# A change to a kernel

A Trainium2 kernel in raw Bass for eight cores. Each change is traced through the code before it is run; then its result is given, and at the end why.

## The inputs

From the reference program:

~~~python
D_MODEL = 1024
BATCH = 2
SEQ = 8192
DEPTH = 1
ATTN_HEADS = 8
HEAD_DIM = 64
ATTN_W = ATTN_HEADS * HEAD_DIM
MOBA_BLOCK = 256
MOBA_TOPK = 3
Q_CHUNK = 64
POOL_GROUPS = 4
POOL_GROUP_W = 128
POOL_W = POOL_GROUPS * POOL_GROUP_W
POOL_WINDOWS = (2, 4, 8, 16)
NUM_BUCKETS = 32
MAX_DISTANCE = 128
D_FF = 2816
CONV_W = 3
EPS = 1e-6
IN_W = 3 * ATTN_W + POOL_W + 2 * D_MODEL
def setup_inputs(seed: int = 0) -> dict:
    key = jax.random.key(seed)
    ks = jax.random.split(key, 20)
    L, D = DEPTH, D_MODEL
    nrm = lambda k, shape, s: jax.random.normal(k, shape, jnp.float32) * s
    return {
        "x": nrm(ks[0], (BATCH, SEQ, D), 1.0),
        "c": nrm(ks[1], (BATCH, D), 1.0),
        "ada_w": nrm(ks[2], (L, D, 6 * D), 0.1 * D ** -0.5),
        "ada_b": nrm(ks[3], (L, 6 * D), 0.02),
        "norm1_g": 1.0 + nrm(ks[4], (L, D), 0.05),
        "w_in": nrm(ks[5], (L, D, IN_W), D ** -0.5),
        "q_norm_g": 1.0 + nrm(ks[6], (L, HEAD_DIM), 0.05),
        "k_norm_g": 1.0 + nrm(ks[7], (L, HEAD_DIM), 0.05),
        "rel_bias": nrm(ks[8], (NUM_BUCKETS, ATTN_HEADS), 0.5),
        "pool_w": nrm(ks[9], (L, POOL_GROUPS, POOL_GROUP_W, POOL_GROUP_W), POOL_GROUP_W ** -0.5),
        "pool_scale": 1.0 + nrm(ks[10], (L, POOL_W), 0.1),
        "w_branch_attn": nrm(ks[11], (L, ATTN_W, D), ATTN_W ** -0.5),
        "w_branch_pool": nrm(ks[12], (L, POOL_W, D), POOL_W ** -0.5),
        "w_out": nrm(ks[13], (L, D, D), D ** -0.5),
        "norm2_g": 1.0 + nrm(ks[14], (L, D), 0.05),
        "w_up": nrm(ks[15], (L, D, 2 * D_FF), D ** -0.5),
        "conv_w": nrm(ks[16], (L, CONV_W, 2 * D_FF), CONV_W ** -0.5),
        "conv_b": nrm(ks[17], (L, 2 * D_FF), 0.02),
        "w_down": nrm(ks[18], (L, D_FF, D), D_FF ** -0.5),
    }
~~~

## The kernel

This version passes the check below. Parts that the changes do not touch are left out, as marked.

~~~python
import numpy as np
import ml_dtypes
from contextlib import ExitStack
import concourse.bass as bass
import concourse.mybir as mybir
from concourse.bass_utils import run_bass_kernel_spmd
F32 = mybir.dt.float32
BF16 = mybir.dt.bfloat16
AF = mybir.ActivationFunctionType
ALU = mybir.AluOpType
AX = mybir.AxisListType
NEG = -30000.0
# ... lines 13 to 17 left out
def build_nc():
# ... lines 19 to 56 left out
    SGS = nc.dram_tensor("SGS", [16, 128, QT], BF16, kind="Internal").ap()
# ... lines 58 to 61 left out
    with st:
        arena = st.enter_context(nc.sbuf_tensor("arena", [128, ARENA_KB * 256], F32))
        psum = st.enter_context(nc.psum_tensor("psum", [128, 4096], F32))
        a16 = arena.bitcast(BF16)
        ps16 = psum.bitcast(BF16)
        class Alloc:
# ... lines 68 to 70 left out
            def __call__(self, shape, dt, parts=128):
# ... lines 72 to 75 left out
                off = self.off
                self.off += (n * esz + 63) // 64 * 64
                assert self.off <= self.limit, (self.off, self.limit)
                base = arena if dt == F32 else a16
                v = base[0:parts, off // esz: off // esz + n]
# ... lines 81 to 85 left out
        def sem(name):
            return st.enter_context(nc.semaphore(name))
        def bank(i, n=512, parts=128, off=0):
            return psum[0:parts, i * 512 + off: i * 512 + off + n]
# ... lines 90 to 96 stand in the diff
        gk256 = G([1], F32)
        hflag = G([16], F32)
        onesb = G([2], BF16)
        negh = G([8], F32)
        kmeanT = G([8, 32], BF16)
        cT = G([8], F32)
        cact = G([8], F32)
        ada1c = G([16], F32)
        g1c = G([8], F32)
        mod1c = G([16], F32)
        G1c = G([8], F32)
        mod2c = G([32], F32)
        ada2c = G([32], F32)
        g2c = G([8], F32)
        G2c = G([8], F32)
        GM = Alloc(2.5, 26.5)
        gA = GM([17, 32], F32)
        gB = GM([17, 32], F32)
        gE = GM([17, 32], F32)
        Mf = GM([17, 96], BF16)
# ... lines 117 to 122 stand in the diff
        aacc0 = Alloc(26.5, 34.5)([2048], F32)
        T0 = Alloc(44.5, 129)
        Wqp = T0([8, 1024], BF16)
        Wkv = T0([8, 1024], BF16)
# ... lines 127 to 134 left out
        Kst = [T0([4, 512], BF16) for _ in range(2)]
        T1a = Alloc(129, 184)
        adaw = [T1a([2048], F32) for _ in range(6)]
# ... lines 138 to 146 left out
        sgst = T1c([16, 256], BF16)
# ... lines 148 to 151 left out
        TK = Alloc(205, 206)
        kms = TK([4, 32], F32)
        kmp = TK([4, 32], BF16)
# ... lines 155 to 224 left out
        win_v = win_d.rearrange("(k p) c -> p k c", p=128)
        adaw_v = adaw_d.rearrange("(k p) c -> k p c", p=128)
        KS_v = KS.rearrange("(hp two) d t -> (two d) hp t", two=2)
        QS_v = QS.rearrange("(hp two) d t -> (two d) hp t", two=2)
        VS_v = VS.rearrange("h p x -> p h x")
        SGS_v = SGS.rearrange("g p t -> p g t")
        wup_v = wup_d.rearrange("(k p) c -> p k c", p=128)
        wd_v = wdown_d.rearrange("(k p) c -> p k c", p=128)
        xoT_v = xoT_d.rearrange("(k p) t -> p k t", p=128)
        X1S_v = X1S.rearrange("(k p) t -> p k t", p=128)
        order = list(range(16)) + [64, 65] + list(range(16, 64))
        NPOS = len(order)
        own = lambda wt: wt < 64 and wt % 8 >= 6
        RING = (1, 2, 5, 3)
        gate_step = []
        waiting = []
        for pos in range(NPOS):
            if pos >= 1:
                wt = order[pos - 1]
                if wt < 56 and wt % 8 == 7:
                    waiting += [(wt // 8, gt) for gt in range(0, 16, 2)]
# ... lines 246 to 249 left out
        gate_tail = waiting + [(7, gt) for gt in range(0, 16, 2)]
        nsq_s, nsum_s, nrs0_s, nrs_s, kn_s = (sem(n) for n in ("norm_sq", "norm_sum", "norm_rs0", "norm_rs", "norm_done"))
        v_s, p_s, sg_s = (sem(n) for n in ("v_done", "p_done", "sg_done"))
        grp, last_grp = {}, {}
        freed = []
        norm_no, v_no, p_no, sg_no = {}, {}, {}, {}
# ... lines 256 to 269 left out
        for pos, wt in enumerate(order):
# ... lines 271 to 282 left out
        for pos in range(NPOS + 2):
            if pos >= 2 and order[pos - 2] < 64:
                ct_no["k", pos - 2] = len(ct_no)
            if 1 <= pos <= NPOS and (own(order[pos - 1]) or order[pos - 1] >= 64):
                ct_no["q", pos - 1] = len(ct_no)
        cT_in, g1c_in, ada1c_in, gk_in, gq_in, hflag_in = (sem(n) for n in ("cT_in", "g1c_in", "ada1c_in", "gk_in", "gq_in", "hflag_in"))
        adaw_in = [sem("adaw_in_then_x1_out%d" % i) for i in range(8)]
        Wkv_in = [sem("Wkv_in%d" % i) for i in range(2)]
        Wqp_in = [sem("Wqp_in%d" % i) for i in range(2)]
        Wg_in = [sem("Wg_in%d" % i) for i in range(4)]
        xt_in = [sem("xt_in%d" % i) for i in range(4)]
        const_s, idsel_s, ident_s, cact_s = (sem(n) for n in ("const", "idsel", "ident", "cact"))
        mod0_s, modmm_s, mod1_s, gq_s = (sem(n) for n in ("mod_acc", "mod_mm", "mod_cols", "gq"))
        xsq_s, xrs0_s, xrs_s, hb_s, tr_s, hT_s, hTh_s = (
            sem(n) for n in ("x_sq", "x_rs0", "x_rs", "x_scaled", "h_tr", "hT_done", "hTh_done"))
        mm_s, ctmm_s, ct_s = (sem(n) for n in ("proj_mm", "kq_tr", "kq_copied"))
        vst_out = [sem("vst_out%d" % i) for i in range(2)]
# ... lines 300 to 306 stand in the diff
                return hTs[pos % 2]
            return hTg[(wt // 8) % 2][:, :, (wt % 8 - 6) * 128:(wt % 8 - 5) * 128]
        has_q = lambda pos: own(order[pos]) or order[pos] >= 64
        tr_bank = lambda pos: 0 if pos % 2 == 0 else 7
        def sync_x(e, pos):
            wt = order[pos]
# ... lines 313 to 337 stand in the diff
                    wt = order[pos - 1]
# ... lines 339 to 341 left out
                if 2 <= pos <= NPOS + 1:
                    wt = order[pos - 2]
                    if wt < 64 and wt % 8 == 7:
                        sl = wt // 8
                        e.wait_ge(ct_s, ct_no["q", pos - 2] + 1)
                        e.dma_start(out=QS_v[:, :, sl * 256:(sl + 1) * 256], in_=Qst[sl % 2]).then_inc(qst_out[sl % 2], 16)
                    if wt == 65:
                        e.wait_ge(ct_s, ct_no["q", pos - 2] + 1)
                        e.dma_start(out=QS_v[:, :, 2048:2064], in_=Qsth).then_inc(qsth_out, 16)
                if pos >= 3:
                    wt = order[pos - 3]
                    if wt < 64 and wt % 4 == 3:
                        e.wait_ge(ct_s, ct_no["k", pos - 3] + 1)
                        e.dma_start(out=KS_v[:, :, (wt - 3) * 128:(wt + 1) * 128], in_=Kst[(wt // 4) % 2]).then_inc(kst_out[(wt // 4) % 2], 16)
                if 1 <= pos <= NPOS:
                    for sl, gt in gate_step[pos - 1]:
# ... lines 358 to 374 stand in the diff
            e.wait_ge(hb_s, pos + 1)
            if pos >= 2:
                e.wait_ge(hT_s, pos - 1)
            for k in range(8):
                tr = e.transpose(bank16(tr_bank(pos))[:, k * 128:(k + 1) * 128], hb[pos % 3][:, k * 128:(k + 1) * 128], ident_bf)
            tr.then_inc(tr_s, 1)
# ... lines 381 to 383 left out
        def tensor_gates(e, sl, gt):
            gi = grp["g", (sl, gt)]
            zb = RING[gi % 4]
            tensor_free(e, gi)
            if sl == 8:
# ... lines 389 to 392 left out
            else:
                for u in range(2):
                    for k in range(8):
                        mm = e.matmul(bank(zb, 256, off=u * 256), lhsT=Wg[:, k, (gt + u) * 128:(gt + u + 1) * 128], rhs=hTg[sl % 2][:, k, :],
                                      start=k == 0, stop=k == 7)
            mm.then_inc(mm_s, 1)
        def tensor_proj(e, kind, pos, W, col):
            gi = grp[kind, pos]
            zb = RING[gi % 4]
# ... lines 402 to 406 left out
        def tensor_tr_kq(e, kind, pos):
            n = ct_no[kind, pos]
            src = knp[pos % 3] if kind == "k" else qnp[pos % 2]
            e.wait_ge(kn_s, norm_no[kind, pos] + 1)
# ... lines 411 to 427 stand in the diff
                if pos < NPOS:
                    wt = order[pos]
                    e.wait_ge(hT_s, pos + 1)
                    if wt < 64:
                        if pos == 0:
                            e.wait_ge(Wkv_in[0], 16)
                        tensor_proj(e, "k", pos, Wkv, 0)
                        if pos == 0:
                            e.wait_ge(Wkv_in[1], 16)
                        tensor_proj(e, "v", pos, Wkv, 512)
# ... lines 438 to 445 left out
                if pos < NPOS:
                    for sl, gt in gate_step[pos]:
                        if sl == 0 and gt % 4 == 0:
                            e.wait_ge(Wg_in[gt // 4], 16)
# ... lines 450 to 455 left out
        def scalar_mod(e):
            e.wait_ge(cT_in, 16)
            e.activation(out=cact, in_=cT, func=AF.Silu).then_inc(cact_s, 1)
# ... lines 459 to 468 left out
        def scalar_nsq(e, kind, pos):
# ... lines 470 to 474 left out
            e.activation(out=sq[ni % 2], in_=bank(RING[gi % 4]), func=AF.Square).then_inc(nsq_s, 1)
        def scalar_v(e, pos):
# ... lines 477 to 482 left out
            e.copy(Vst[gv].rearrange("p h (t d) -> p h t d", d=64)[:, :, tlv, :],
                   bank(RING[gi % 4]).rearrange("p (h d) -> p h d", d=64)).then_inc(v_s, 1)
        def scalar_p(e, pos):
            wt = order[pos]
# ... lines 487 to 489 left out
            e.copy(dst, bank(RING[gi % 4])).then_inc(p_s, 1)
        def scalar_kT(e, pos):
            wt = order[pos]
            gk_, tlk = (wt // 4) % 2, wt % 4
# ... lines 494 to 500 stand in the diff
            e.wait_ge(ctmm_s, ct_no["q", pos] + 1)
            if wt < 64:
                sl, tl = wt // 8, wt % 8 - 6
                if tl == 0 and sl >= 2:
                    e.wait_ge(qst_out[sl % 2], 16 * (sl // 2))
                e.activation(out=Qst[sl % 2][:, :, tl * 128:(tl + 1) * 128], in_=bank16(4, 512).rearrange("p (h t) -> p h t", t=128),
                             func=AF.Copy, scale=gqcol).then_inc(ct_s, 1)
            else:
                g = wt - 64
                for hp in range(4):
                    a = e.activation(out=Qsth[:, hp, g * 8:(g + 1) * 8].rearrange("p (i c) -> p i c", c=2),
                                     in_=bank16(4)[:, hp * 128:(hp + 1) * 128].rearrange("p (i r) -> p i r", r=32)[:, :, 30:32],
                                     func=AF.Copy, scale=gqcol)
                a.then_inc(ct_s, 1)
        def scalar_gates(e, sl, gt):
            gi = grp["g", (sl, gt)]
            zb = RING[gi % 4]
            e.wait_ge(mm_s, gi + 1)
# ... lines 519 to 526 stand in the diff
                scalar_xsq(e, pos)
            e.wait_ge(gq_s, 2)
            for pos in range(NPOS + 2):
                if pos + 4 < NPOS:
                    scalar_xsq(e, pos + 4)
                if pos < NPOS:
                    if order[pos] < 64:
# ... lines 534 to 538 left out
                if pos >= 2 and order[pos - 2] < 64:
                    scalar_kT(e, pos - 2)
                if pos < NPOS:
                    for sl, gt in gate_step[pos]:
                        scalar_gates(e, sl, gt)
                if 1 <= pos <= NPOS and has_q(pos - 1):
                    scalar_qT(e, pos - 1)
        def scalar_gate_tail(e):
            for sl, gt in gate_tail:
                scalar_gates(e, sl, gt)
        def vector_mod(e):
# ... lines 550 to 571 stand in the diff
            e.wait_ge(mod1_s, 1)
            e.scalar_tensor_tensor(out=G1c, in0=mod1c[:, 8:16], scalar=1.0, in1=g1c, op0=ALU.add, op1=ALU.mult).then_inc(mod1_s, 1)
            e.wait_ge(mod1_s, 2)
        def vector_xscale(e, pos):
            sm = small[:, (pos % 8) * 4:(pos % 8) * 4 + 4]
            e.wait_ge(xrs_s, pos + 1)
            if pos >= 3:
                e.wait_ge(tr_s, pos - 2)
            e.tensor_scalar(out=hb[pos % 3], in0=xt[pos % 4], scalar1=sm[:, 2:3], scalar2=None, op0=ALU.mult).then_inc(hb_s, 1)
        def vector_hT(e, pos):
            wt = order[pos]
            e.wait_ge(tr_s, pos + 1)
            if not own(wt):
                if pos >= 2:
                    e.wait_ge(mm_s, last_grp[pos - 2] + 1)
                if pos in (18, 19):
                    e.wait_ge(hTh_s, pos - 17)
            elif wt >= 16:
                e.wait_ge(mm_s, grp["g", (wt // 8 - 2, 14)] + 1)
            dst = hT_of(pos)
            for k in range(8):
                v = e.tensor_scalar(out=dst[:, k, :], in0=bank16(tr_bank(pos))[:, k * 128:(k + 1) * 128], scalar1=G1c[:, k:k + 1], scalar2=mod1c[:, k:k + 1],
                                    op0=ALU.mult, op1=ALU.add)
            v.then_inc(hT_s, 1)
        def vector_nsum(e, kind, pos):
# ... lines 597 to 599 left out
            e.tensor_reduce(out=sm, in_=sq[ni % 2].rearrange("p (h d) -> p h d", d=64), axis=AX.X, op=ALU.add).then_inc(nsum_s, 1)
        def vector_nmul(e, kind, pos):
# ... lines 602 to 608 left out
            if before:
                e.wait_ge(ctmm_s, ct_no[kind, before[-1]] + 1)
            e.tensor_tensor(out=dst.rearrange("p (h d) -> p h d", d=64), in0=bank(RING[gi % 4]).rearrange("p (h d) -> p h d", d=64),
                            in1=sm.unsqueeze(2).to_broadcast([128, 8, 64]), op=ALU.mult).then_inc(kn_s, 1)
# ... lines 613 to 627 stand in the diff
                if wt >= 64:
                    g = wt - 64
# ... lines 630 to 634 left out
                    if has_q(pos):
                        vector_nmul(e, "k", pos)
# ... lines 637 to 650 stand in the diff
                e.dma_start(out=Wg[:, :, i * 512:(i + 1) * 512], in_=win_v[:, :, 2048 + i * 512:2560 + i * 512]).then_inc(Wg_in[i], 16)
        def gpsimd_xrs(e, pos):
            sm = small[:, (pos % 8) * 4:(pos % 8) * 4 + 4]
            e.wait_ge(xsq_s, pos + 1)
            e.tensor_scalar(out=sm[:, 2:3], in0=sm[:, 0:1], scalar1=1.0 / 1024.0, scalar2=EPS, op0=ALU.mult, op1=ALU.add).then_inc(xrs0_s, 1)
            e.wait_ge(xrs0_s, pos + 1)
            e.tensor_tensor(out=sm[:, 2:3], in0=sm[:, 2:3], in1=negh[:, 0:1], op=ALU.pow).then_inc(xrs_s, 1)
        def gpsimd_nrs(e, kind, pos):
# ... lines 659 to 662 left out
            e.tensor_scalar(out=b, in0=a, scalar1=1.0 / 64.0, scalar2=EPS, op0=ALU.mult, op1=ALU.add).then_inc(nrs0_s, 1)
# ... lines 664 to 673 left out
        n_norm, n_ct, n_grp, n_sg = len(norm_no), len(ct_no), len(freed), len(sg_no)
# ... lines 675 to 708 left out
        ROW_HEADS = (2, 3, 4, 5)
        ADA_PE = {33: 0, 35: 1}
# ... lines 711 to 718 stand in the diff
        tab_in = [sem("%s_in" % n) for n in ("validb", "notown", "traw", "cmask", "rb31")]
        ada_in = [sem("ada_in%d" % i) for i in range(2)]
# ... lines 721 to 732 left out
        def sync_ada(e, h, k):
# ... lines 734 to 738 left out
            e.dma_start(out=ada2[k % 2], in_=adaw_v[k, :, ADA[h] * 1024:(ADA[h] + 1) * 1024]).then_inc(ada_in[k % 2], 16)
# ... lines 740 to 747 left out
        def sync_attention(e):
            e.wait_ge(kmp_s, 1)
            kmT4 = kmeanT[0:64].rearrange("p (hp two) b -> p hp two b", two=2)
            e.dma_start(out=kmT4[:, :, 0, :], in_=kmp[0:64]).then_inc(kmt_in, 16)
            e.dma_start(out=kmT4[:, :, 1, :], in_=kmp[64:128]).then_inc(kmt_in, 16)
# ... lines 753 to 756 left out
            e.wait_ge(qsth_out, 16)
            e.wait_ge(hb_s, NPOS)
            sync_head(e, 0)
            e.wait_ge(ctmm_s, n_ct)
            for i, (dst, src) in enumerate(((validb, validb_d), (notown, notown_d), (Tnear, traw_d), (cmask, cmask_d), (rb31, rb31_d))):
# ... lines 762 to 768 stand in the diff
                if p == 3 and h < 7:
                    sync_head(e, h + 1)
# ... lines 771 to 791 left out
        def gpsimd_ada(e, h, k):
            i = h - 1
            e.wait_ge(ada_in[k % 2], 16 * (4 * i + k // 2 + 1))
            if k == 0:
                if i:
                    e.wait_ge(adamm_s, 2 * i)
                e.tensor_scalar(out=aacc, in0=ada2[0], scalar1=cact[:, 0:1], scalar2=None, op0=ALU.mult).then_inc(ada_s, 1)
            else:
                e.wait_ge(ada_s, 8 * i + k)
                e.tensor_scalar(out=adat, in0=ada2[k % 2], scalar1=cact[:, k:k + 1], scalar2=None, op0=ALU.mult).then_inc(adat_s, 1)
                e.wait_ge(adat_s, 7 * i + k)
                e.tensor_tensor(out=aacc, in0=aacc, in1=adat, op=ALU.add).then_inc(ada_s, 1)
        def gpsimd_attention(e):
            e.wait_ge(mm_s, last_grp[NPOS - 1] + 1)
            e.wait_ge(ctmm_s, n_ct)
            gpsimd_const(e, 0)
# ... lines 808 to 814 stand in the diff
            for h in range(1, 8):
# ... lines 816 to 819 left out
        def tensor_gate1(e, h, part, zb):
            hb_ = h % 2
            if part == "a":
                e.wait_ge(qa_in[hb_], 16 * (h // 2 + 1))
                if h == 0:
                    e.wait_ge(qz_s, 3)
                    e.wait_ge(kmt_in, 32)
                elif h == 1:
                    e.wait_ge(qz_s, 5)
            else:
                e.wait_ge(gv_s, GOPS * h + 1)
            for ti in (range(16) if part == "a" else (16,)):
                mm = e.matmul(bank(zb, 32, off=ti % 16 * 32), lhsT=Qaug[hb_][0:96, ti * 128:(ti + 1) * 128], rhs=kmeanT[0:96, h, :], start=True, stop=True)
            mm.then_inc(gate1_s, 1)
        def tensor_gateT(e, h, part, zb):
            e.wait_ge(gv_s, GOPS * h + 13 + "abc".index(part))
            for ti in {"a": range(8), "b": range(8, 16), "c": (16,)}[part]:
                tr = e.transpose(ps16[0:96, zb * 1024 + ti % 8 * 128:zb * 1024 + ti % 8 * 128 + 128], Mf[:, ti, :], ident_bf)
            tr.then_inc(gateT_s, 1)
        def tensor_scores(e, it):
# ... lines 840 to 843 left out
            if it["p"] == 0:
                e.wait_ge(gv_s, GOPS * (h + 1))
# ... lines 846 to 854 left out
            for i, (s, n, kind, slot, first, last) in enumerate(it["units"]):
                for ktl in range(2):
                    kt = 2 * n + ktl
# ... lines 858 to 864 left out
        def tensor_slot_free(e, h, slot):
            if slot >= 2:
                e.wait_ge(fin_s, slot - 1)
            if slot % 9 == 5 and h < 7:
                e.wait_ge(gv_s, GOPS * (h + 1) + 2)
# ... lines 870 to 910 left out
        def tensor_between(e, h, p):
# ... lines 912 to 920 left out
                    tensor_gateT(e, h + 1, part[1], out_bank(9 * h + 7))
            if h in ROW_HEADS and p in ADA_PE:
                tensor_ada(e, h, ADA_PE[p])
        def tensor_attention(e):
            e.wait_ge(km1_s, 1)
            tensor_gate1(e, 0, "a", 6)
            tensor_gate1(e, 0, "b", 7)
            tensor_gate_tail(e)
            e.wait_ge(sg_s, n_sg)
            e.wait_ge(ct_s, n_ct)
            e.wait_ge(hT_s, NPOS)
# ... lines 932 to 940 left out
                tensor_between(e, it["h"], it["p"])
# ... lines 942 to 950 stand in the diff
            e.wait_ge(kn_s, n_norm)
            e.wait_ge(vst_out[0], 128)
            e.wait_ge(vst_out[1], 128)
            for it in items:
# ... lines 955 to 962 left out
                e.activation(out=pf[:, lo:n], in_=psum[:, sp * 1536 + lo:sp * 1536 + n], func=AF.Exp).then_inc(ex_s, 1)
        gmb = gm.unsqueeze(2).to_broadcast([128, 17, 32])
        def vector_gate(e, h, op, zb):
            if op in (0, 1):
                e.wait_ge(gate1_s, 2 * h + op + 1)
                if h == 0 and op == 0:
                    e.wait_ge(tab_in[0], 16)
                    e.wait_ge(hb_s, NPOS)
            elif op < 13:
                e.wait_ge(gv_s, GOPS * h + op)
            else:
                e.wait_ge(gateT_s, 3 * h + op - 12)
                if h == 1:
                    e.wait_ge(qz_s, 5)
            if op == 0:
                g = e.tensor_tensor(out=gA[:, 0:16], in0=bank(zb).rearrange("p (t n) -> p t n", n=32), in1=validb[:, 0:16], op=ALU.add)
            elif op == 1:
                g = e.tensor_tensor(out=gA[:, 16], in0=bank(zb, 32), in1=validb[:, 16], op=ALU.add)
            elif op in (2, 5, 8):
                g = e.tensor_reduce(out=gm, in_=gA if op == 2 else gB, axis=AX.X, op=ALU.max)
            elif op in (3, 6):
                g = e.tensor_tensor(out=gE, in0=gA if op == 3 else gB, in1=gmb, op=ALU.is_equal)
            elif op in (4, 7):
                g = e.scalar_tensor_tensor(out=gB, in0=gE, scalar=-2e30, in1=gA if op == 4 else gB, op0=ALU.mult, op1=ALU.add)
            elif op == 9:
                g = e.tensor_scalar(out=gm, in0=gm, scalar1=-1e29, scalar2=None, op0=ALU.max)
            elif op == 10:
                g = e.tensor_tensor(out=gE, in0=gA, in1=gmb, op=ALU.is_ge)
            elif op == 11:
                g = e.tensor_scalar(out=gE, in0=gE, scalar1=1.0, scalar2=-NEG, op0=ALU.subtract, op1=ALU.mult)
            elif op == 12:
                if h == 0:
                    e.wait_ge(tab_in[1], 16)
                    e.wait_ge(qz_s, 3)
                elif h >= 2:
                    e.wait_ge(gateT_s, 3 * h)
                g = e.tensor_tensor(out=Mf[:, :, 64:96], in0=gE, in1=notown, op=ALU.mult)
            else:
                c0, n = ((0, 1024), (1024, 1024), (2048, 128))[op - 13]
                g = e.tensor_copy(Qaug[h % 2][64:96, c0:c0 + n], ps16[64:96, zb * 1024:zb * 1024 + n])
            g.then_inc(gv_s, 1)
        def vector_fin(e, h, slot, oc, nq):
# ... lines 1005 to 1010 left out
            e.tensor_tensor(out=attnT[lo:lo + 64, h // 2, oc:oc + nq], in0=o[lo:lo + 64], in1=R[lo:lo + 64, 0:nq], op=ALU.mult).then_inc(fin_s, 1)
# ... lines 1012 to 1025 left out
        def vector_bias(e, it):
            h, sp = it["h"], it["sp"]
            if it["kind"] == "halo":
# ... lines 1029 to 1031 left out
                e.tensor_tensor(out=sf, in0=sf, in1=tn, op=ALU.add).then_inc(bias_s, 1)
                return
            for i, (s, n, kind, slot, first, last) in enumerate(it["units"]):
                bk = 3 * sp + i
                if kind == "own":
                    e.wait_ge(qk_s, it["unit0"] + i + 1)
                    e.tensor_tensor(out=bank(bk, 384, off=128), in0=bank(bk, 384, off=128), in1=Tnear[:, h, 0:384], op=ALU.add).then_inc(bias_s, 1)
                elif kind == "adj":
                    e.wait_ge(qk_s, it["unit0"] + i + 1)
                    e.tensor_tensor(out=bank(bk, 128, off=256), in0=bank(bk, 128, off=256), in1=Tnear[:, h, 256:384], op=ALU.add).then_inc(bias_s, 1)
        def vector_mod_row(e, h, c):
            i = h - 2
            e.wait_ge(adamm_s, 2 * i + c + 1)
            if i and c == 0:
# ... lines 1046 to 1054 stand in the diff
            for i in (2, 3, 4):
                e.wait_ge(tab_in[i], 16)
            for h in range(8):
                e.scalar_tensor_tensor(out=Tnear[:, h, :], in0=Tnear[:, h, :], scalar=rb31[:, h:h + 1], in1=cmask, op0=ALU.subtract, op1=ALU.add).then_inc(tn_s, 1)
            for op in range(13, 16):
                vector_gate(e, 0, op, op - 13)
            e.wait_ge(tn_s, 8)
            behind, n_pvslot = [], 0
            for it in items:
# ... lines 1064 to 1068 left out
                if h < 7:
                    for op in GATE_DVE.get(p, ()):
                        vector_gate(e, h + 1, op, out_bank(9 * h + (5 if op < 2 else 7)))
# ... lines 1072 to 1080 left out
        for ci in (2, 3):
# ... lines 1082 to 1086 left out
        after = {}
        for ci in range(3):
# ... lines 1089 to 1092 left out
        after[25] = [("ssq", 4, 0)]
# ... lines 1094 to 1101 left out
        for kind, ci, x in mseq + [("ssq", 3, 0), ("rb", 3, 0)] + [("h2", 3, ct) for ct in range(8)]:
# ... lines 1103 to 1121 left out
        last_h2 = {0: (0, 7), 1: (1, 7), 2: (2, 7), 4: (4, 0), 3: (3, 7)}
        n_rb = sorted(rb_no, key=lambda c: rb_no[c])
        Wba_in, Wbp_in, poolw_in, Wout_in = (sem(n) for n in ("Wba_in", "Wbp_in", "poolw_in", "Wout_in"))
        ptab_in = sem("ptab_in")
        sgc_in = [sem("sgc_in%d" % i) for i in range(3)]
        xT_in = [sem("xT_in%d" % i) for i in range(8)]
        xTh_in = sem("xTh_in")
        x1_out = adaw_in
        plmm_s, plcp_s, brmm_s, brd_s, mg_s = (sem(n) for n in ("pool_mm", "pool_cp", "br_mm", "br_gated", "merged"))
        omm_s, x1_s, sq_s, eps_s, rs_s, hi_s, hl_s, rb_s, h2f_s, h2T_s, mod2_s = (
            sem(n) for n in ("out_mm", "x1", "x1_sq", "x1_eps", "x1_rs", "rs_hi", "rs_hilo", "rs_bcast", "h2_scaled", "h2T", "mod2"))
# ... lines 1133 to 1136 left out
        def sync_merge_tables(e):
            e.wait_ge(pv_s, head_end[6])
            for i, (dst, src) in enumerate(((Am, amat_d), (AH, ah_d), (AHH, ahh_d), (pscale, pscale_d))):
                e.dma_start(out=dst, in_=src).then_inc(ptab_in, 16)
            e.wait_ge(gv_s, 8 * GOPS)
# ... lines 1142 to 1154 left out
            e.dma_start(out=sgc[b % 3][:, 0, 0:n], in_=SGS[mt, :, tok0:tok0 + n]).then_inc(sgc_in[b % 3], 16)
            e.dma_start(out=sgc[b % 3][:, 1, 0:n], in_=SGS[8 + mt, :, tok0:tok0 + n]).then_inc(sgc_in[b % 3], 16)
# ... lines 1157 to 1163 stand in the diff
            branches = [(ci, x) for kind, ci, x in mseq if kind == "branch"]
            e.wait_ge(sgsh_out, 16)
# ... lines 1166 to 1172 left out
            e.dma_start(out=xTh, in_=xhT_d.rearrange("(k p) t -> p k t", p=128)).then_inc(xTh_in, 16)
# ... lines 1174 to 1181 left out
        def sync_x1(e, ci, p):
            e.wait_ge(x1_s, x1_no[ci, 2 * p + 1] + 1)
            e.dma_start(out=X1S_v[:, 2 * p:2 * p + 2, ci * 512:(ci + 1) * 512], in_=xT[ci % 2][:, 2 * p:2 * p + 2, :]).then_inc(x1_out[4 * (ci % 2) + p], 16)
        def tensor_pone(e, ci, g):
# ... lines 1186 to 1188 left out
            for tl in range(4):
# ... lines 1190 to 1194 left out
                else:
                    sl = ti // 2
# ... lines 1197 to 1284 left out
        def scalar_h2(e, ci, ct):
            n = h2_no[ci, ct]
            e.wait_ge(h2f_s, n + 1)
            e.activation(out=h2T[:, ct, 2 * ci:2 * ci + 2, 2:258], in_=h2f[n % 2].rearrange("p (s t) -> p s t", t=256), func=AF.Identity,
                         bias=mod2c[:, 8 + ct:9 + ct]).then_inc(h2T_s, 1)
        def scalar_merge(e):
            for kind, ci, x in mseq:
                if kind == "pone":
# ... lines 1293 to 1297 left out
                    e.copy(pooledT[x], bank(pl_bank(ci, x))).then_inc(plcp_s, 1)
# ... lines 1299 to 1305 left out
                elif kind == "phalo":
                    e.wait_ge(plmm_s, pl_no["pone", 4, 0] + 1)
                    e.wait_ge(plmm_s, pl_no["ptwo", 0, 0] + 1)
                    e.copy(pooledT[0][:, 0:64], bank(1, 64)).then_inc(plcp_s, 1)
# ... lines 1310 to 1317 left out
        def vector_mod2(e):
# ... lines 1319 to 1321 left out
            e.tensor_tensor(out=mod2c, in0=mod2c, in1=ada2c, op=ALU.add).then_inc(mod2_s, 1)
            e.wait_ge(mod2_s, 1)
            e.scalar_tensor_tensor(out=G2c, in0=mod2c[:, 16:24], scalar=1.0, in1=g2c, op0=ALU.add, op1=ALU.mult).then_inc(mod2_s, 1)
            e.wait_ge(mod2_s, 2)
        def vector_eps(e, ci):
# ... lines 1327 to 1331 left out
            e.tensor_scalar(out=rsm[0:p, 0:w], in0=bank(o_bank("ssq", ci, 0), w, p), scalar1=1.0 / 1024.0, scalar2=EPS, op0=ALU.mult, op1=ALU.add).then_inc(eps_s, 1)
# ... lines 1333 to 1341 left out
        def vector_h2(e, ci, ct):
# ... lines 1343 to 1346 left out
            if ci < 4:
                e.scalar_tensor_tensor(out=h2f[n % 2], in0=xT[ci % 2][:, ct, :], scalar=G2c[:, ct:ct + 1], in1=bank(0), op0=ALU.mult, op1=ALU.mult).then_inc(h2f_s, 1)
# ... lines 1349 to 1358 left out
        def vector_merge(e):
            vector_mod2(e)
            for kind, ci, x in mseq:
                if kind == "branch":
# ... lines 1363 to 1368 left out
                    e.tensor_tensor(out=t1[b % 2][:, 0:n], in0=bank(2 + b % 2, n), in1=sgc[b % 3][:, 0, 0:n], op=ALU.mult).then_inc(brd_s, 1)
                    e.tensor_tensor(out=t2[b % 2][:, 0:n], in0=bank(4 + b % 2, n), in1=sgc[b % 3][:, 1, 0:n], op=ALU.mult).then_inc(brd_s, 1)
                elif kind == "out":
                    n = br_cols(ci)[0]
                    xs_ = xbuf(ci)[:, x, :]
                    e.wait_ge(omm_s, o_no["out", ci, x] + 1)
                    if x % 2 == 0:
                        e.wait_ge(*((xTh_in, 16) if ci == 4 else (xT_in[4 * (ci % 2) + x // 2], 16 * (ci // 2 + 1))))
                    e.scalar_tensor_tensor(out=xs_, in0=bank(o_bank("out", ci, x), n), scalar=mod2c[:, x:x + 1], in1=xs_, op0=ALU.mult, op1=ALU.add).then_inc(x1_s, 1)
                elif kind == "ssq":
                    vector_eps(e, ci)
                elif kind == "rb":
# ... lines 1381 to 1390 left out
        def gpsimd_merge(e):
            for kind, ci, x in mseq:
                if kind == "branch":
# ... lines 1394 to 1399 left out
                    e.tensor_tensor(out=mv[:, x, :], in0=t1[b % 2][:, 0:n], in1=t2[b % 2][:, 0:n], op=ALU.add).then_inc(mg_s, 1)
# ... lines 1401 to 1424 left out
        def gpsimd_channel(e):
            e.wait_ge(brmm_s, len(br_no))
            for fp in range(3):
                gpsimd_wup(e, fp)
# ... lines 1429 to 1435 stand in the diff
                e.dma_start(out=Wd_row(fp), in_=wd_v[:, fp, :]).then_inc(Wd_in, 16)
                e.wait_ge(silu_s, fp + 1)
                e.wait_ge(c2_s, half_end[fp, 1] + 1)
                e.tensor_tensor(out=mT[:, fp, :].rearrange("p (s t) -> p s t", t=256), in0=sgu, in1=ub[1], op=ALU.mult).then_inc(mT_s, 1)
        def sync_channel(e):
            e.wait_ge(brmm_s, len(br_no))
# ... lines 1442 to 1448 stand in the diff
            for n in range(32):
                e.wait_ge(dx_s, n + 1)
                c, ct = n // 8, n % 8
                e.dma_start(out=out_d[ct * 128:(ct + 1) * 128, c * 512:(c + 1) * 512], in_=ot[n % 4]).then_inc(out_out[n % 4], 16)
# ... lines 1453 to 1456 left out
        def sync_x1l(e, n):
            c, ct = n // 8, n % 8
            e.dma_start(out=x1l[n % 4], in_=X1S_v[:, ct, c * 512:(c + 1) * 512]).then_inc(x1l_in[n % 4], 16)
# ... lines 1460 to 1496 left out
        def tensor_down(e, n, rows):
            c, ct = n // 8, n % 8
            for i in rows:
                if n == 0 and i == 20:
                    e.wait_ge(mT_s, 21)
                mm = e.matmul(bank(n % 4), lhsT=Wd_row(i)[:, ct * 128:(ct + 1) * 128], rhs=mT[:, i, c * 512:(c + 1) * 512], start=i == 0, stop=i == 21)
            if 21 in rows:
                mm.then_inc(dmm_s, 1)
        def scalar_step(e, j):
# ... lines 1506 to 1512 left out
            if which == 1 and st_ == (3 if fp == 0 else 1):
# ... lines 1514 to 1520 stand in the diff
            for j in range(6):
                scalar_step(e, j)
                for ct in ((), (), (0, 1), (2, 3), (4, 5), (6, 7))[j]:
                    scalar_h2(e, 3, ct)
            for j in range(6, n_steps):
                scalar_step(e, j)
        def vector_step(e, j):
# ... lines 1528 to 1531 left out
            e.scalar_tensor_tensor(out=us, in0=up_banks(j, 1), scalar=convw[:, 1, f:f + 1], in1=us, op0=ALU.mult, op1=ALU.add).then_inc(c1_s, 1)
            e.wait_ge(c1_s, j + 1)
            e.scalar_tensor_tensor(out=us, in0=up_banks(j, 0), scalar=convw[:, 0, f:f + 1], in1=us, op0=ALU.mult, op1=ALU.add).then_inc(c2_s, 1)
        def vector_channel(e):
# ... lines 1536 to 1545 left out
            for n in range(32):
# ... lines 1547 to 1550 left out
                e.scalar_tensor_tensor(out=ot[n % 4], in0=bank(n % 4), scalar=mod2c[:, 24 + n % 8:25 + n % 8], in1=x1l[n % 4], op0=ALU.mult, op1=ALU.add).then_inc(dx_s, 1)
# ... lines 1552 to 1711 left out
~~~

## The check

Each version is built for the chip and then run in the instruction-level simulator with its race detector on. The run must end, and the outputs must be finite and agree with the reference within bounds. A version can fail by a data race, a semaphore race, a deadlock, NaN or inf, wrong values, a read of memory that it has not written, or a refusal by the build. The simulator fills memory that was never written with NaN and refuses most reads of bytes that still belong to an earlier tile.

## Change 1, to the kernel above

~~~diff
--- before.py
+++ after.py
@@ -90,7 +90,8 @@
         def bank16(i, n=1024, parts=128):
             return ps16[0:parts, i * 1024: i * 1024 + n]
         G = Alloc(0, 2.5)
-        ident_bf = G([128], BF16)
+        idones = G([130], BF16)
+        ident_bf = idones[:, 0:128]
         onesm = G([128], F32)
         gkcol = G([1], F32)
         gqcol = G([1], F32)
@@ -117,6 +118,7 @@
         validb = GM([17, 32], F32)
         notown = GM([17, 32], BF16)
         gm = GM([17], F32)
+        ksum = GM([4, 64], F32)
         PA = Alloc(26.5, 44.5)
         p_own = PA([NOWN, 512], BF16)
         p_halo = PA([2, 512], BF16)
@@ -300,7 +302,8 @@
         kst_out = [sem("kst_out%d" % i) for i in range(2)]
         qst_out = [sem("qst_out%d" % i) for i in range(2)]
         k1_in = [sem("onehot_in%d" % i) for i in range(2)]
-        qsth_out, sgs_out, sgsh_out = sem("qsth_out"), sem("sgs_out"), sem("sgsh_out")
+        qsth_out, sgsh_out = sem("qsth_out"), sem("sgsh_out")
+        sgs_out = [sem("sgs_out%d" % i) for i in range(2)]
         def hT_of(pos):
             wt = order[pos]
             if not own(wt):
@@ -313,25 +316,29 @@
             if pos >= 4:
                 e.wait_ge(hb_s, pos - 3)
             e.dma_start(out=xt[pos % 4], in_=xw_v[wt] if wt < 64 else xh_d[wt - 64]).then_inc(xt_in[pos % 4], 16)
+        def sync_gates(e, sl, half):
+            e.wait_ge(sg_s, sg_no[sl, 8 * half + 6] + 1)
+            e.dma_start(out=SGS_v[:, 8 * half:8 * half + 8, sl * 256:(sl + 1) * 256], in_=sgst[:, 8 * half:8 * half + 8]).then_inc(sgs_out[half], 16)
         def sync_proj(e):
             e.dma_start(out=cT, in_=cT_d).then_inc(cT_in, 16)
-            for kt in range(8):
-                e.dma_start(out=adaw[kt], in_=adaw_v[kt, :, 0:2048]).then_inc(adaw_in[kt], 16)
-                if kt == 1:
+            for i in range(16):
+                half, kt = i // 8, i % 8
+                e.dma_start(out=adaw[kt][:, half * 1024:(half + 1) * 1024], in_=adaw_v[kt, :, half * 1024:(half + 1) * 1024]).then_inc(adaw_in[kt], 16)
+                if i == 2:
                     e.dma_start(out=g1c, in_=g1c_d).then_inc(g1c_in, 16)
                     e.dma_start(out=ada1c, in_=ada1c_d).then_inc(ada1c_in, 16)
                     e.dma_start(out=gkcol, in_=gkcol_d).then_inc(gk_in, 16)
                     e.dma_start(out=gqcol, in_=gqcol_d).then_inc(gq_in, 16)
                     e.dma_start(out=hflag, in_=hflag_d).then_inc(hflag_in, 16)
-                if kt >= 4:
-                    sync_x(e, kt - 4)
-            for pos in range(4, 7):
+                if i in (8, 14, 15):
+                    sync_x(e, (8, 14, 15).index(i))
+            for pos in range(3, 7):
                 sync_x(e, pos)
             for pos in range(NPOS + 3):
                 if pos + 7 < NPOS:
                     sync_x(e, pos + 7)
                 if pos == 2:
-                    e.wait_ge(mod0_s, 8)
+                    e.wait_ge(mod0_s, 16)
                     e.wait_ge(ident_s, 1)
                     e.dma_start(out=Kaug0[64:96], in_=onehot_d).then_inc(k1_in[0], 16)
                 if 1 <= pos <= NPOS:
@@ -358,17 +365,15 @@
                         if sl == 8:
                             e.wait_ge(sg_s, sg_no[8, 0] + 1)
                             e.dma_start(out=SGS_v[:, :, 2048:2064], in_=sgsh).then_inc(sgsh_out, 16)
-                        elif gt == 14:
-                            e.wait_ge(sg_s, sg_no[sl, 14] + 1)
-                            e.dma_start(out=SGS_v[:, :, sl * 256:(sl + 1) * 256], in_=sgst).then_inc(sgs_out, 16)
+                        elif gt % 8 == 6:
+                            sync_gates(e, sl, gt // 8)
         def sync_gate_tail(e):
             for sl, gt in gate_tail:
-                if gt == 14:
-                    e.wait_ge(sg_s, sg_no[sl, 14] + 1)
-                    e.dma_start(out=SGS_v[:, :, sl * 256:(sl + 1) * 256], in_=sgst).then_inc(sgs_out, 16)
-        def tensor_mod(e):
-            e.wait_ge(mod0_s, 8)
-            for ct in range(16):
+                if gt % 8 == 6:
+                    sync_gates(e, sl, gt // 8)
+        def tensor_mod(e, half):
+            e.wait_ge(mod0_s, 8 * half + 8)
+            for ct in range(8 * half, 8 * half + 8):
                 mm = e.matmul(bank(5, 1, off=ct), lhsT=aacc0[:, ct * 128:(ct + 1) * 128], rhs=onesm[:, 0:1], start=True, stop=True)
             mm.then_inc(modmm_s, 1)
         def tensor_tr_h(e, pos):
@@ -411,17 +416,18 @@
             if n >= 1:
                 e.wait_ge(ct_s, n)
             if kind == "k":
-                wt = order[pos]
                 for hp in range(4):
-                    e.matmul(psum[:, 6 * 512 + hp * 64 + wt: 6 * 512 + hp * 64 + wt + 1], lhsT=src[:, hp * 128:(hp + 1) * 128], rhs=onesb[:, 0:1],
-                             start=True, stop=True)
-            for hp in range(4):
-                tr = e.transpose(bank16(4)[:, hp * 128:(hp + 1) * 128], src[:, hp * 128:(hp + 1) * 128], ident_bf)
+                    tr = e.matmul(bank(4 + hp // 2 * 2, 129, off=hp % 2 * 129), lhsT=src[:, hp * 128:(hp + 1) * 128], rhs=idones[:, 0:129],
+                                  start=True, stop=True)
+            else:
+                for hp in range(4):
+                    tr = e.transpose(bank16(4)[:, hp * 128:(hp + 1) * 128], src[:, hp * 128:(hp + 1) * 128], ident_bf)
             tr.then_inc(ctmm_s, 1)
         def tensor_projections(e):
             e.wait_ge(ident_s, 1)
+            tensor_mod(e, 0)
             tensor_tr_h(e, 0)
-            tensor_mod(e)
+            tensor_mod(e, 1)
             for pos in range(NPOS + 2):
                 if pos + 1 < NPOS:
                     tensor_tr_h(e, pos + 1)
@@ -494,7 +500,9 @@
             e.wait_ge(ctmm_s, ct_no["k", pos] + 1)
             if tlk == 0 and wt >= 8:
                 e.wait_ge(kst_out[gk_], 16 * (wt // 8))
-            e.activation(out=Kst[gk_][:, :, tlk * 128:(tlk + 1) * 128], in_=bank16(4, 512).rearrange("p (h t) -> p h t", t=128),
+            kv = psum[:, 4 * 512:8 * 512].rearrange("p (b x) -> p b x", b=2)[:, :, 0:258].rearrange("p b (two t) -> p b two t", t=129)
+            e.copy(ksum[:, :, wt].rearrange("p (b two) -> p b two", two=2), kv[:, :, :, 128])
+            e.activation(out=Kst[gk_][:, :, tlk * 128:(tlk + 1) * 128].rearrange("p (b two) t -> p b two t", two=2), in_=kv[:, :, :, 0:128],
                          func=AF.Copy, scale=gkcol).then_inc(ct_s, 1)
         def scalar_qT(e, pos):
             wt = order[pos]
@@ -519,8 +527,8 @@
             if sl == 8:
                 e.activation(out=sgsh, in_=bank(zb, 256).rearrange("p (g t) -> p g t", t=16), func=AF.Sigmoid).then_inc(sg_s, 1)
                 return
-            if gt == 0 and sl >= 1:
-                e.wait_ge(sgs_out, 16 * sl)
+            if gt % 8 == 0 and sl >= 1:
+                e.wait_ge(sgs_out[gt // 8], 16 * sl)
             e.activation(out=sgst[:, gt:gt + 2, :], in_=bank(zb).rearrange("p (u t) -> p u t", t=256), func=AF.Sigmoid).then_inc(sg_s, 1)
         def scalar_projections(e):
             for pos in range(4):
@@ -550,22 +558,26 @@
             e.memset(onesm, 1.0).then_inc(const_s, 1)
             e.memset(identf, 1.0).then_inc(const_s, 1)
             e.memset(onesb, 1.0).then_inc(const_s, 1)
+            e.memset(idones[:, 128:130], 1.0).then_inc(const_s, 1)
             e.memset(negh, -0.5).then_inc(const_s, 1)
             e.memset(kmeanT[64:96], 0.0).then_inc(const_s, 1)
             e.wait_ge(idsel_s, 1)
             e.tensor_copy(ident_bf, identf).then_inc(ident_s, 1)
             e.wait_ge(cact_s, 1)
-            for kt in range(8):
-                e.wait_ge(adaw_in[kt], 16)
+            for i in range(16):
+                half, kt = i // 8, i % 8
+                ac, aw = aacc0[:, half * 1024:(half + 1) * 1024], adaw[kt][:, half * 1024:(half + 1) * 1024]
+                e.wait_ge(adaw_in[kt], 16 * half + 16)
                 if kt == 0:
-                    e.tensor_scalar(out=aacc0, in0=adaw[0], scalar1=cact[:, 0:1], scalar2=None, op0=ALU.mult).then_inc(mod0_s, 1)
+                    e.tensor_scalar(out=ac, in0=aw, scalar1=cact[:, 0:1], scalar2=None, op0=ALU.mult).then_inc(mod0_s, 1)
                 else:
-                    e.wait_ge(mod0_s, kt)
-                    e.scalar_tensor_tensor(out=aacc0, in0=adaw[kt], scalar=cact[:, kt:kt + 1], in1=aacc0, op0=ALU.mult, op1=ALU.add).then_inc(mod0_s, 1)
-                if kt >= 6:
-                    vector_xscale(e, kt - 6)
+                    e.wait_ge(mod0_s, i)
+                    e.scalar_tensor_tensor(out=ac, in0=aw, scalar=cact[:, kt:kt + 1], in1=ac, op0=ALU.mult, op1=ALU.add).then_inc(mod0_s, 1)
+                if i == 14:
+                    vector_xscale(e, 0)
+            vector_xscale(e, 1)
             vector_xscale(e, 2)
-            e.wait_ge(modmm_s, 1)
+            e.wait_ge(modmm_s, 2)
             e.wait_ge(ada1c_in, 16)
             e.wait_ge(g1c_in, 16)
             e.tensor_tensor(out=mod1c, in0=bank(5, 16), in1=ada1c, op=ALU.add).then_inc(mod1_s, 1)
@@ -613,15 +625,15 @@
         def vector_projections(e):
             vector_hT(e, 0)
             for pos in range(NPOS + 1):
+                if pos + 1 < NPOS:
+                    vector_hT(e, pos + 1)
+                if pos + 3 < NPOS:
+                    vector_xscale(e, pos + 3)
                 if pos >= 1:
                     if has_q(pos - 1):
                         vector_nmul(e, "q", pos - 1)
                     else:
                         vector_nmul(e, "k", pos - 1)
-                if pos + 1 < NPOS:
-                    vector_hT(e, pos + 1)
-                if pos + 3 < NPOS:
-                    vector_xscale(e, pos + 3)
                 if pos == NPOS:
                     continue
                 wt = order[pos]
@@ -637,14 +649,17 @@
                 if has_q(pos):
                     vector_nsum(e, "q", pos)
         def gpsimd_mod(e):
-            for i in range(2):
-                e.dma_start(out=Wkv[:, :, i * 512:(i + 1) * 512], in_=win_v[:, :, 512 + i * 512:1024 + i * 512]).then_inc(Wkv_in[i], 16)
-            e.wait_ge(const_s, 5)
+            e.wait_ge(const_s, 6)
             e.affine_select(out=identf, in_=identf, pattern=[[-1, 128]], compare_op=ALU.is_equal, fill=0.0, base=0,
                             channel_multiplier=1).then_inc(idsel_s, 1)
-            for pos in range(4):
+            e.wait_ge(mod0_s, 9)
+            e.dma_start(out=Wkv[:, :, 0:512], in_=win_v[:, :, 512:1024]).then_inc(Wkv_in[0], 16)
+            gpsimd_xrs(e, 0)
+            e.wait_ge(mod0_s, 14)
+            e.dma_start(out=Wkv[:, :, 512:1024], in_=win_v[:, :, 1024:1536]).then_inc(Wkv_in[1], 16)
+            for pos in range(1, 4):
                 gpsimd_xrs(e, pos)
-            e.wait_ge(mod0_s, 8)
+            e.wait_ge(mod0_s, 16)
             e.dma_start(out=Wqp[:, :, 0:512], in_=win_v[:, :, 0:512]).then_inc(Wqp_in[0], 16)
             e.dma_start(out=Wqp[:, :, 512:1024], in_=win_v[:, :, 1536:2048]).then_inc(Wqp_in[1], 16)
             for i in range(4):
@@ -711,8 +726,8 @@
         ADA_DVE = {33: 0, 37: 1}
         qk_s, bias_s, ex_s, pv_s, pvslot_s, rden_s, fin_s = (
             sem(n) for n in ("scores", "biased", "exp_done", "pv_done", "slot_summed", "rden", "attn_done"))
-        gate1_s, gv_s, gateT_s, km0_s, km1_s, kmp_s, kmt_in = (
-            sem(n) for n in ("gate_mm", "gate_dve", "gate_tr", "kms0", "kms1", "kmp", "kmt_in"))
+        gate1_s, gv_s, gateT_s, km1_s, kmp_s, kmt_in = (
+            sem(n) for n in ("gate_mm", "gate_dve", "gate_tr", "kms", "kmp", "kmt_in"))
         qa_in = [sem("qa_in%d" % i) for i in range(2)]
         ka_in = [sem("ka_in%d" % i) for i in range(2)]
         vld_in, vaug_s, v1_s, qz_s, tn_s = (sem(n) for n in ("vld_in", "vaug", "vones", "qzero", "tnear"))
@@ -762,7 +777,8 @@
                 e.dma_start(out=dst, in_=src).then_inc(tab_in[i], 16)
             sync_gate_tail(e)
             e.wait_ge(mm_s, n_grp)
-            e.wait_ge(sgs_out, 128)
+            e.wait_ge(sgs_out[0], 128)
+            e.wait_ge(sgs_out[1], 128)
             e.dma_start(out=Kaug1[64:96], in_=onehot_d).then_inc(k1_in[1], 16)
             for it in items:
                 h, p = it["h"], it["p"]
@@ -808,7 +824,8 @@
             e.memset(Mf, 0.0).then_inc(qz_s, 1)
             gpsimd_vaug(e, 0)
             e.wait_ge(mm_s, n_grp)
-            e.wait_ge(sgs_out, 128)
+            e.wait_ge(sgs_out[0], 128)
+            e.wait_ge(sgs_out[1], 128)
             e.wait_ge(vst_out[0], 128)
             e.wait_ge(vst_out[1], 128)
             gpsimd_const(e, 1)
@@ -942,9 +959,6 @@
             for it in behind:
                 tensor_pv(e, it)
         def scalar_kmean(e):
-            ksv = psum[:, 6 * 512: 6 * 512 + 256].rearrange("p (h b two) -> p h b two", h=4, two=2)
-            e.wait_ge(ctmm_s, n_ct)
-            e.copy(kms, ksv[:, :, :, 0]).then_inc(km0_s, 1)
             e.wait_ge(km1_s, 1)
             e.activation(out=kmp, in_=kms, func=AF.Copy, scale=gk256).then_inc(kmp_s, 1)
         def scalar_attention(e):
@@ -1046,9 +1060,9 @@
                 e.wait_ge(mods_out, 16 * i)
             e.tensor_copy(modrow[0:1, c * 512:(c + 1) * 512], bank(out_bank(9 * h + 6), parts=1)).then_inc(arow_s, 1)
         def vector_kmean(e):
-            ksv = psum[:, 6 * 512: 6 * 512 + 256].rearrange("p (h b two) -> p h b two", h=4, two=2)
-            e.wait_ge(km0_s, 1)
-            e.tensor_tensor(out=kms, in0=kms, in1=ksv[:, :, :, 1], op=ALU.add).then_inc(km1_s, 1)
+            ksv = ksum.rearrange("p h (b two) -> p h b two", two=2)
+            e.wait_ge(ct_s, n_ct)
+            e.tensor_tensor(out=kms, in0=ksv[:, :, :, 0], in1=ksv[:, :, :, 1], op=ALU.add).then_inc(km1_s, 1)
         def vector_attention(e):
             for op in range(13):
                 vector_gate(e, 0, op, 6 if op == 0 else 7)
@@ -1157,7 +1171,7 @@
         def sync_xT(e, ci, p):
             q = 4 * (ci % 2) + p
             if ci >= 2:
-                e.wait_ge(x1_out[q], 32)
+                e.wait_ge(x1_out[q], 48)
                 e.wait_ge(h2f_s, h2_no[ci - 2, 2 * p + 1] + 1)
             e.dma_start(out=xT[ci % 2][:, 2 * p:2 * p + 2, :], in_=xoT_v[:, 2 * p:2 * p + 2, ci * 512:(ci + 1) * 512]).then_inc(xT_in[q], 16)
         def sync_merge(e):
@@ -1429,7 +1443,7 @@
             gpsimd_rs(e, 3)
             e.wait_ge(h2T_s, len(h2_no))
             for i in range(8):
-                e.wait_ge(x1_out[i], 48)
+                e.wait_ge(x1_out[i], 64)
             for fp in range(22):
                 if fp >= 1 and fp + 2 < 22:
                     gpsimd_wup(e, fp + 2)
@@ -1442,7 +1456,7 @@
             e.dma_start(out=convw, in_=convw_d).then_inc(conv_in, 16)
             e.dma_start(out=convb, in_=convb_d).then_inc(conv_in, 16)
             for i in range(8):
-                e.wait_ge(x1_out[i], 48)
+                e.wait_ge(x1_out[i], 64)
             e.wait_ge(mT_s, 22)
             for n in range(4):
                 sync_x1l(e, n)
@@ -1514,7 +1528,7 @@
                 e.wait_ge(c2_s, half_end[fp, 0] + 1)
                 if fp == 0:
                     for i in range(4):
-                        e.wait_ge(x1_out[i], 48)
+                        e.wait_ge(x1_out[i], 64)
                 e.activation(out=sgu, in_=ub[0], func=AF.Silu).then_inc(silu_s, 1)
         def scalar_channel(e):
             e.wait_ge(conv_in, 32)
~~~

### Trace

1. Hunks in order.
 - `ident_bf` becomes columns 0:128 of `idones` [130] in G.
 - `ksum` [4,64] F32 joins GM.
 - `sgs_out` becomes two semaphores.
 - `sync_gates` is new. `sync_proj` loads each `adaw[kt]` in two column halves, both incrementing `adaw_in[kt]`, and moves the x loads.
 - Gate stores are split by half. `tensor_mod` is split by half (PSUM bank 5).
 - `tensor_tr_kq` uses matmuls against `idones` into banks 4 and 6 for k.
 - `scalar_kT` reads those banks and fills `ksum`; `scalar_gates` waits per half.
 - `vector_mod` gains a memset and 16 accumulation steps; `mod0_s` now ends at 16 and `modmm_s` at 2.
 - `vector_projections` moves hT and xscale before nmul.
 - `gpsimd_mod` delays the Wkv loads.
 - `km0_s` is removed; `sgs_out` waits are doubled; the kmean functions change.
 - `x1_out` (the same semaphores as `adaw_in`) thresholds rise from 32/48 to 48/64.

2. Space in G, limit 2.5 KiB = 2560 bytes, each tile rounded to 64. idones 260→320, onesm 512 (832). Six small tiles gkcol, gqcol, gk256, hflag, onesb, negh: 384 (1216). kmeanT 512 (1728). cT, cact, ada1c, g1c, mod1c, G1c: 384 (2112). mod2c and ada2c: 256 (2368). g2c, G2c: 128 (2496). It fits. GM grows by 1024 to 14208 of 24576.

3. Is column 128 of `idones` written before use? `e.memset(idones[:, 128:130], 1.0).then_inc(const_s, 1)` is one of six const increments. GpSimd waits `const_s, 6`, then gives `idsel_s`; Vector waits for that before the identity copy and `ident_s`. Tensor waits `ident_s`, so the ones column is ordered through completions. Six increments match the new constant 6.

4. The k path. Each matmul yields 129 fp32 columns: 128 transposed tokens and the token sum. `bank(4 + hp // 2 * 2, 129, off=hp % 2 * 129)`: hp=0 is bank 4 at 0, hp=1 bank 4 at 129, hp=2 and 3 bank 6 likewise, ending at 258 of 512. Each group is one matmul with start, so a later clear of bits harms nothing already summed. `kv` takes psum 2048:4096 as b=2 of 1024 columns, hence banks 4 and 6, and its (two, t=129) split agrees. Output and input of the activation are both [128,2,2,128].
 Bank 6 is in neither RING (1,2,5,3) nor tr_bank (0,7). The next kq write waits `ct_s, n`. Nothing collides here in the printed lines.

5. `ksum`: is every column written, and the read ordered? wt runs over 0..63, one column each. The copy precedes the activation carrying `ct_s` on the same engine, whose queue is strict FIFO. `vector_kmean` waits `ct_s, n_ct`, and `km1_s` follows; Tensor's use of banks 6 and 7 waits `km1_s`. Removing `km0_s` takes its wait and its increment together. Whether another projection tile lies over GM's bytes 13184 to 14208 depends on left-out allocations, so that stays undecided.

6. `adaw` loads. The loop runs `for i in range(16)` with `half, kt = i // 8, i % 8` and ends in `.then_inc(adaw_in[kt], 16)`.
 First trip: i=0 writes adaw[0] columns 0:1024 and adds 16 to adaw_in[0]. i=7 does the same for adaw[7]. i=8 writes adaw[0] columns 1024:2048 and adds 16 to the same adaw_in[0]. The last, i=15, adds to adaw_in[7].
 Consumer: `e.wait_ge(adaw_in[kt], 16 * half + 16)`. At i=0 the wait is adaw_in[0] ≥ 16; at i=8 it is ≥ 32.
 Question: can the first wait be met by the second load? Something would have to hold the issue of i=8 until i=0 has landed or been consumed. Between them sync issues g1c, ada1c, gkcol, gqcol, hflag and the loads 3 to 7. None carries a wait. The `sync_x(e, 0)` after i=8 has its `hb_s` wait only for `pos >= 4`. Sync therefore never waits on `mod0_s` or `adaw_in` inside the loop, and both loads of adaw[0] can be in flight at once.

7. Does the queue order close it? The Trainium skill's DMA page says completion is not FIFO per issuing engine. It also says two in-flight DMAs sharing one semaphore can let a wait for 16·(k+1) pass early, because the later DMA's engine completions fill the count. With adaw_in[0] that is exact: some +1s of load 8 plus some of load 0 can reach 16 before load 0 has all landed. Nothing else Vector waits on covers load 0; `cact_s` concerns cT. The same holds for kt = 1..7. So the wait ≥ 16 can be met by either load's increments, and the half-0 read of `adaw[kt]` is not ordered by it.

8. Other counters. For q = 4..7, `x1_out[q]` starts at 32 after both halves, the ci=1 store gives 48 and ci=3 gives 64; q = 0..3 gets ci=0 and ci=2. So `sync_xT` at 48 and the channel waits at 64 match. Each `sgs_out[half]` gets eight increments, 128, and the reuse wait `16 * sl` precedes the next overwrite, so those do not overlap in the faulty way.

9. Could the mod prologue hang? Vector's i=8 gives mod0_s 9, letting GpSimd run xrs(0); i=13 gives 14; xscale(0) comes after i=14. Tensor does mod half 0 at 8, tr_h(0) after hb_s 1, half 1 at 16. Vector's `modmm_s, 2` comes after xscale(2), which needs xrs(2) after mod0_s 14. No cycle appears. Half 1 of aacc0 is written while Tensor reads half 0: the columns are disjoint.

10. Could the vector reorder hang? At iteration pos, hT(pos+1) needs `tr_s` pos+2 from the start of Tensor's iteration pos, and for non-own tiles `last_grp[pos-1]`. The q nmul of pos-1, or for a tile without q its k nmul, now follows it. A hang would need a group of pos-1 four ring places after the unfreed one; gate counts per step are in left-out lines. Eight gates per eight positions suggests one or two per step, too few; this is not a finding.

11. Weighing. The certain fault in the printed lines is the shared `adaw_in[kt]`: two unordered loads, and a wait at 16 that either can help meet. It arises at the very first accumulation, before any projection. The undecided ksum overlay and ring depth come later. The forecast is that the race detector reports a semaphore race on `adaw_in`; the remaining doubt is whether it treats loads from one queue as ordered.

Verdict before the run: it fails with a semaphore race (chance of passing: 12 in 100).

### Result

The version failed with a semaphore race.

~~~text
SemaphoreRace: SP (I-60) increments semaphore 114:adaw_in_then_x1_out0 from 16 to 32 and is not ordered after DVE (I-20477)'s wait for it >= 16, which can be met by SP (I-47) (incremented it to 16) and also by this update: on hardware the wait may pass after either.
~~~

## Trying a fix

Steps 6 and 7 found it: I-47 is the half-0 load of `adaw[0]`, I-60 the half-1 load, and DVE's I-20477 the wait at 16. The repair must order each second load after the first; a wait in `sync_proj` does so for all eight without more semaphores.

~~~diff
--- before.py
+++ after.py
@@ -324,4 +324,6 @@
             for i in range(16):
                 half, kt = i // 8, i % 8
+                if half == 1:
+                    e.wait_ge(adaw_in[kt], 16)
                 e.dma_start(out=adaw[kt][:, half * 1024:(half + 1) * 1024], in_=adaw_v[kt, :, half * 1024:(half + 1) * 1024]).then_inc(adaw_in[kt], 16)
                 if i == 2:
~~~

Only the half-0 load can bring `adaw_in[kt]` to 16 before `sync_proj` passes its new wait, so the second increment follows the counted one. The half-0 loads wait for nothing, so no cycle arises, and the totals 32, 48 and 64 stay. No space or semaphore is added. The remaining risk is a hidden second fault: the place of `ksum` over left-out tiles, or the reordered `vector_projections` against the ring of four banks. Chance of passing: 82 in 100.

The patched version passed the check.

The run confirms that the new wait in `sync_proj` removes the reported race and that it hid no second fault that the check finds; the patched version was not run on a chip. It cures the fault: the half-1 load of `adaw[kt]` is issued after its half-0 load has landed. It gives up the overlap of those two loads, and later sync issues queue behind the wait. Ordering each second load after the first is not the only repair, as the try has it. A wait in `sync_proj` for `mod0_s` at `kt + 1` before the half-1 load would put its increment after Vector's wait. A semaphore per half would also remove this race, if the later totals on `x1_out` were adapted and the kernel had enough semaphores left or shared some. The wait for `mod0_s` was not run.

## Why change 1 failed

An increment that a wait for at least a count did not count is safe when it is ordered after the wait or after the increments that the wait counted. The repair supplies the second order. Before the change each `adaw_in[kt]` had one load, and its next increments came later, as `x1_out`.

A chip could be harmed by the failing version: the Trainium skill's DMA page reports stale reads in one trn2 test program from a semaphore shared this way, so half 0 could be multiplied before it lands.

The trace in hindsight. Steps 6 and 7 decided it, and they hold. Step 6's list of what sync issues in between leaves out loads 1 and 2, which carry no wait either.

Recounted: G ends at 2496 of 2560 bytes, GM at 14208 of 24576, six increments of `const_s`, `x1_out` at 32, 48 and 64.

Step 5's doubt about an overlay of `ksum` and step 10's "one or two per step" rest on left-out lines. The patched version keeps `ksum` and the new order in `vector_projections` as the change made them and passes, so neither brings a fault that the check finds.

To carry over. When one DMA is split into two that increment the same semaphore and a wait uses the lower threshold, check that something holds the second's issue until the first has landed or the first's wait has passed. If nothing does, the lower threshold does not identify the first load.
